# A change to a kernel

A Trainium2 kernel in Tile. Each change is traced through the code before it is run; then its result is given, and at the end why.

## The inputs

From the reference program:

~~~python
D_MODEL = 1024
BATCH = 1
SEQ = 256
DEPTH = 2
N_HEADS = 16
HEAD_DIM = D_MODEL // N_HEADS
D_FF = ((8 * D_MODEL // 3 + 127) // 128) * 128
CONV_WIDTH = 3
CHUNK = 64
Q_BLOCK = 128
N_A_LAYERS = DEPTH // 2
N_B_LAYERS = DEPTH - N_A_LAYERS
RMS_EPS = 1e-6
FORGET_BIAS = 3.0
N_MIXERS = 2
N_POOL_LAYERS = (DEPTH + N_MIXERS - 1) // N_MIXERS
N_MLA_LAYERS = DEPTH // N_MIXERS
EXPAND = 2
POOL_WIDTH = EXPAND * D_MODEL
POOL_WINDOWS = (2, 4, 8, 16)
N_POOL_GROUPS = len(POOL_WINDOWS)
POOL_GROUP = POOL_WIDTH // N_POOL_GROUPS
QK_NOPE_DIM = 128
QK_ROPE_DIM = 64
QK_HEAD_DIM = QK_NOPE_DIM + QK_ROPE_DIM
V_HEAD_DIM = 128
Q_LORA_RANK = 384
KV_LORA_RANK = 256
MLA_WIDTH = N_HEADS * V_HEAD_DIM
MLA_IN_WIDTH = Q_LORA_RANK + KV_LORA_RANK + QK_ROPE_DIM + MLA_WIDTH
ROPE_THETA = 10000.0
EPS = 1e-6
_drawn_inputs = setup_inputs
def setup_inputs(seed=0):
    out = dict(first_inputs(seed))
    for name, value in second_inputs(seed + 1).items():
        if name != "x":
            out[name + "_2"] = value
    return out
def setup_inputs(seed=0):
    import zlib
    import numpy as np
    out = dict(_drawn_inputs(seed))
    spreads = {}
    factors = {'pool_norm_2': 8.0,
     'pool_scale_2': 8.0,
     'mla_norm_2': 8.0,
     'mla_q_norm_2': 22.293,
     'mla_kv_norm_2': 25.73,
     'final_norm_2': 7.694}
    for name, (base, spread) in spreads.items():
        noise = np.random.default_rng([zlib.crc32(name.encode()), seed]).standard_normal(out[name].shape)
        drawn = base * np.exp(spread * noise) if base else spread * noise
        out[name] = __import__('jax').numpy.asarray(drawn.astype(out[name].dtype))
    for name, factor in factors.items():
        out[name] = (out[name] * factor).astype(out[name].dtype)
    return out
~~~

## The kernel

This version passes the check below. Parts that the changes do not touch are left out, as marked.

~~~python
from contextlib import ExitStack
import concourse.bass as bass
import concourse.tile as tile
from concourse import mybir
from concourse._compat import with_exitstack
F32 = mybir.dt.float32
F32R = mybir.dt.float32r
BF16 = mybir.dt.bfloat16
I32 = mybir.dt.int32
AF = mybir.ActivationFunctionType
ALU = mybir.AluOpType
PSUM = bass.MemoryType.PSUM
P = 128
S = 256
NT = S // P
D = 1024
KD = D // P
H = 16
DFF = 2816
NF = DFF // P
PW = 2048
EPS = 1e-6
NEG = -3.0e38
RAWW = 2048
TW = 1024
L3 = 384
WBUFS = 8
RAWB = 3
NLE_SET = 6
@with_exitstack
def tile_net(ctx: ExitStack, tc: tile.TileContext, t, out):
# ... lines 32 to 34 left out
    cst = ctx.enter_context(tc.tile_pool(name="cst", bufs=1))
    rawp = ctx.enter_context(tc.tile_pool(name="rawp", bufs=RAWB))
    whp = ctx.enter_context(tc.tile_pool(name="whp", bufs=WBUFS))
    wlp = ctx.enter_context(tc.tile_pool(name="wlp", bufs=WBUFS))
    gp = ctx.enter_context(tc.tile_pool(name="gp", bufs=3))
    nat = ctx.enter_context(tc.tile_pool(name="nat", bufs=2))
    jk = ctx.enter_context(tc.tile_pool(name="jk", bufs=1))
    sm = ctx.enter_context(tc.tile_pool(name="sm", bufs=4))
    atp = ctx.enter_context(tc.tile_pool(name="atp", bufs=1))
    pacc = ctx.enter_context(tc.tile_pool(name="pacc", bufs=4, space=PSUM))
    pmm = ctx.enter_context(tc.tile_pool(name="pmm", bufs=4, space=PSUM))
    def hi_copy(hi, src, scale=1.0):
        act.activation(out=hi, in_=src, func=AF.Copy, scale=scale)
    def lo_sub(lo, src, hi, scale=None, eng=None):
        if scale is None:
            (eng or dve).tensor_tensor(out=lo, in0=src, in1=hi.bitcast(F32), op=ALU.subtract)
        else:
            dve.scalar_tensor_tensor(out=lo, in0=src, scalar=scale, in1=hi.bitcast(F32),
                                     op0=ALU.mult, op1=ALU.subtract)
    def split(hi, lo, src, scale=None):
        hi_copy(hi, src, 1.0 if scale is None else scale)
        lo_sub(lo, src, hi, scale)
    def mm3(ps, l, r, first, last):
        pe.matmul(ps, lhsT=l[0], rhs=r[0], start=first, stop=False)
        pe.matmul(ps, lhsT=l[0], rhs=r[1], start=False, stop=False)
        pe.matmul(ps, lhsT=l[1], rhs=r[0], start=False, stop=last)
    def mm3s(ps, ls, rs, first, last):
        n = len(ls)
        for m in range(n):
            pe.matmul(ps, lhsT=ls[m][0], rhs=rs[m][0], start=first and m == 0, stop=False)
            pe.matmul(ps, lhsT=ls[m][0], rhs=rs[m][1], start=False, stop=False)
        for m in range(n):
            pe.matmul(ps, lhsT=ls[m][1], rhs=rs[m][0], start=False, stop=last and m == n - 1)
    def acc_tile(name):
        return pacc.tile([P, 512], F32, tag="acc", name=name)
    def acc_pair(name):
        return [acc_tile(name + str(n)) for n in range(2)]
    def mm_tile(name):
        return pmm.tile([P, 512], F32, tag="mm", name=name)
    def tok(i):
        return slice(i * P, (i + 1) * P)
    def table_set(i):
        act.add_instruction(mybir.InstLoadActFuncSet(
            act_func_set_id=i, name=nc.get_next_instruction_name()))
    specs, parts = [], []
    def add_w(view, by, uses=1, need=None, scale=None, tw=TW):
        a, b = view.shape[1], view.shape[2]
        if by == "k":
# ... lines 83 to 93 left out
        return len(specs) - 1
    def cols(w, c0, n, by="c", uses=1, scale=None):
        return add_w(w[:, c0:c0 + n].rearrange("(k p) c -> p k c", p=P), by, uses, scale=scale)
    def rows(w, k0, n, uses=NT, need=None, tw=TW):
        return add_w(w[k0 * P:(k0 + n) * P, :].rearrange("(k p) c -> p k c", p=P), "k", uses, need,
                     tw=tw)
    loaded, forced = {}, []
    nxt = dict(load=0, hi=0, lo=0)
    def load_w(upto):
        while nxt["load"] <= min(upto, len(specs) - 1):
            v = specs[nxt["load"]][0]
            raw = rawp.tile([P, RAWW], F32, tag="raw", name="raw")
# ... lines 106 to 115 left out
    def bg_hi():
# ... lines 117 to 121 left out
        k0, k1, c0, c1 = q["cut"]
        for nm, pl_ in (("wh", whp), ("wl", wlp)):
            w = pl_.tile([P, TW], F32R, tag=nm, name=nm)
# ... lines 125 to 129 left out
    def bg_lo():
        while nxt["lo"] < nxt["hi"]:
            n = nxt["lo"]
            q = parts[n]
            lo_sub(q["wl"], q.pop("raw"), q["wh"], q["scale"])
            nxt["lo"] += 1
            if n == specs[q["chunk"]][1][-1]:
                load_w(q["chunk"] + RAWB)
    def bg(m=1):
        for _ in range(m):
            bg_lo()
            if not bg_hi():
                break
        bg_lo()
    def get_w(i):
        def at(k, c0, n):
            for m in specs[i][1]:
                q = parts[m]
# ... lines 148 to 158 left out
        return at
    def add_v(w, c0):
        return [[rows(w[:, c0 + 512 * n:c0 + 512 * (n + 1)], 4 * c, 4, tw=512 if len(specs) < 2 else TW)
                 for c in range(2)] for n in range(2)]
    w_qkv = t["sb_w_qkv"][0]
    W = {}
# ... lines 165 to 169 left out
    DOWN = list(range(2, NF)) + list(range(2))
    def add_ffn(l):
        wu, wd = t["w_up"][l], t["w_down"][l]
        for c in range(NF // 2):
            by = ("k", NT) if c < 1 else ("c", 1)
            W["up_g", l, c] = cols(wu, 256 * c, 256, *by)
            W["up_u", l, c] = cols(wu, DFF + 256 * c, 256, *by)
        for f in DOWN[::2]:
            W["down", l, f // 2] = rows(wd, f, 2)
# ... lines 179 to 182 left out
    for c in range(4):
        W["fx_q", c] = cols(t["fox_w_q"][0], 256 * c, 256, scale=0.125)
        W["fx_k", c] = cols(w_kvf, 256 * c, 256)
    W["fx_o"] = [rows(t["fox_w_o"][0], 2 * c, 2) for c in range(4)]
    add_ffn(1)
    wpi = t["pool_w_in_2"][0]
    def add_pool(nm, g, c):
        by = ("k", NT) if nm == "p_u" and g == 0 else ("c", 1)
        W[nm, g, c] = cols(wpi, (0 if nm == "p_u" else PW) + 512 * g + 256 * c, 256, *by)
    def add_pool_o(g):
        W["p_o", g] = [rows(t["pool_w_out_2"][0], 4 * g + 2 * c, 2) for c in range(2)]
    def add_pool_g(g):
        W["p_g", g] = add_w(t["pool_w_group_2"][0, g].rearrange("(k p) c -> p k c", p=P), "k")
# ... lines 196 to 213 left out
    def add_mz(g):
        for c in range(2 * g, 2 * g + 2):
            W["m_z", c] = cols(wmi, 704 + 256 * c, 256)
# ... lines 217 to 224 left out
    def get_rows(idx, n=2):
        at = [get_w(i) for i in idx]
        return lambda k, c0, m: at[k // n](k % n, c0, m)
    h = cst.tile([P, NT, D], F32, name="h")
    def load_x(i):
        for n in range(2):
            s_ = slice(512 * n, 512 * n + 512)
            nc.sync.dma_start(out=h[:, i, s_], in_=t["x"][0, tok(i), s_])
    load_x(0)
    def gain(name, idx=None, eng=None):
        g = gp.tile([P, D], F32, tag="g", name="g")
        src = t[name][idx] if idx is not None else t[name]
        n = src.shape[0]
        (eng or nc.sync).dma_start(out=g[:, :n], in_=src.unsqueeze(0).to_broadcast([P, n]))
        return g
    g_pre = gain("sb_pre_g", 0)
    load_w(RAWB - 1)
    ident = cst.tile([P, P], F32, name="ident")
    pool.memset(ident, 0.0)
    pool.affine_select(out=ident, in_=ident, pattern=[[-1, P]], compare_op=ALU.not_equal,
                       fill=1.0, base=0, channel_multiplier=1)
    epsc = cst.tile([P, 2], F32, name="epsc")
    pool.memset(epsc[:, 0:1], EPS)
    pool.memset(epsc[:, 1:2], -0.5)
    cosT = cst.tile([P, NT, 64], F32, name="cosT")
    sinT = cst.tile([P, NT, 64], F32, name="sinT")
    def mean_sq(srcs, n):
        ss = sm.tile([P, 2], F32, tag="ss", name="ss")
        for j, x in enumerate(srcs):
            junk = jk.tile([P, 512], BF16, tag="junk", name="junk")
            act.activation(out=junk[:, :x.shape[1]], in_=x, func=AF.Square, scale=float(n) ** -0.5,
                           accum_out=ss[:, j:j + 1])
        return ss[:, 0:len(srcs)]
    def rstd_of(ss, tag="rstd"):
        r = sm.tile([P, 1], F32, tag=tag, name="rstd")
        s0 = ss[:, 0:1]
        pool.tensor_tensor(out=s0, in0=s0, in1=epsc[:, 0:1], op=ALU.add)
        if ss.shape[1] == 2:
            pool.tensor_tensor(out=s0, in0=s0, in1=ss[:, 1:2], op=ALU.add)
        pool.tensor_tensor(out=r, in0=s0, in1=epsc[:, 1:2], op=ALU.pow)
        return r
    def transpose_split(src, dst, i, nb):
        for b in range(0, nb, 4):
            m = min(4, nb - b)
            ps = mm_tile("psT")
            for j in range(m):
                pe.transpose(ps[:, tok(j)], src[:, tok(b + j)], ident)
            pv = ps[:, 0:m * P].rearrange("p (k c) -> p k c", k=m)
            split(dst[0][:, b:b + m, tok(i)], dst[1][:, b:b + m, tok(i)], pv)
    HALF = [slice(n * 512, (n + 1) * 512) for n in range(2)]
    def scaled(i, r, g):
        a = nat.tile([P, D], F32, tag="a", name="a")
        for s_ in HALF:
            dve.scalar_tensor_tensor(out=a[:, s_], in0=h[:, i, s_], scalar=r, in1=g[:, s_],
                                     op0=ALU.mult, op1=ALU.mult)
        return a
    def norm_pre(i, g):
        ss = mean_sq([h[:, i, s_] for s_ in HALF], D)
        bg_lo()
        r = rstd_of(ss, "rn")
        return scaled(i, r, g), r
    def post_add(i, acc, g):
        ss = mean_sq(acc, D)
        y = nat.tile([P, D], F32, tag="a", name="y")
        for n, s_ in enumerate(HALF):
            dve.tensor_tensor(out=y[:, s_], in0=acc[n], in1=g[:, s_], op=ALU.mult)
        r = rstd_of(ss)
        def add():
            for s_ in HALF:
                dve.scalar_tensor_tensor(out=h[:, i, s_], in0=y[:, s_], scalar=r,
                                         in1=h[:, i, s_], op0=ALU.mult, op1=ALU.add)
        return add
    def plain_add(i, acc):
        for n, s_ in enumerate(HALF):
            dve.tensor_tensor(out=h[:, i, s_], in0=acc[n], in1=h[:, i, s_], op=ALU.add)
        return lambda: None
    def new_aT():
        return (atp.tile([P, KD, S], F32R, tag="aTh", name="aTh"),
                atp.tile([P, KD, S], F32R, tag="aTl", name="aTl"))
    def proj_A(ps, aT, w, c0, nk, m=P):
        for k in range(nk):
            mm3(ps, w(k, c0, m), (aT[0][:, k, :], aT[1][:, k, :]), k == 0, k == nk - 1)
    def out_rows(acc, i, oT, w, ks, first, last, by_half=False, hook=None, at=0):
        steps = [(j, n) for j in range(len(ks)) for n in range(2)]
        if by_half:
            steps = [(j, n) for n in range(2) for j in range(len(ks))]
        for m, (j, n) in enumerate(steps):
            if hook is not None and m == at:
                hook()
            ko, kw = ks[j]
# ... lines 315 to 317 left out
            l = (o[0][:, ko, tok(i)], o[1][:, ko, tok(i)])
            mm3(acc[n], l, w(kw, n * 512, 512), first and j == 0,
                last and j == len(ks) - 1)
    def nat_start(aT, views, hook):
        at = [get_w(v) for v in views]
        res = []
        for i in range(NT):
            acc = acc_tile("accS")
            for c in range(2):
                for k in range(0, KD, 4):
# ... lines 328 to 333 left out
            x = nat.tile([P, D], F32, tag="a", name="xs")
            act.activation(out=x[:, 0:512], in_=acc, func=AF.Copy)
            res.append(x)
            bg(4)
        return res
    def values_all(xT, views, vv, hooks, mixed=False):
        for n in range(2):
            w = get_rows(views[n], 4)
# ... lines 342 to 345 left out
            for i, k in steps:
                if k == 0:
                    acc[i] = acc_tile("accV")
                if (n, i, k) in hooks:
                    hooks[n, i, k]()
# ... lines 351 to 357 left out
                if (n, i, KD) in hooks:
                    hooks[n, i, KD]()
                split(vv[0][:, i, HALF[n]], vv[1][:, i, HALF[n]], acc[i])
                if n == i == 0:
                    bg(2)
    def nat_T(ps, xs, c):
        for i in range(NT):
            pe.transpose(ps[:, tok(i)], xs[i][:, tok(c)], ident)
    def edge(tail0, tail1, acc, add, g, dst):
        tail0()
# ... lines 368 to 378 left out
    def attention(s0, s1, s2, s3, post, w_ids, oT, g_post, dst, hook, late, acc0_tile):
# ... lines 380 to 394 left out
        acc0 = [acc0_tile(f"accO{n}") for n in range(2)]
        out_rows(acc0, 0, oT, wo, K8[0:4], True, False)
        s3(KD - 3)
        s2(KD - 2)
        s1(KD - 1)
        post(KD - 1)
        acc1 = acc_pair("accO")
        out_rows(acc0, 0, oT, wo, K8[4:5], False, False)
        out_rows(acc1, 1, oT, wo, K8[0:3], True, False)
        s3(KD - 2)
        s2(KD - 1)
        post(KD)
        out_rows(acc0, 0, oT, wo, K8[5:7], False, False)
        bg(1)
        s3(KD - 1)
        out_rows(acc1, 1, oT, wo, K8[3:4], False, False)
        bg(1)
        return edge(lambda: out_rows(acc0, 0, oT, wo, K8[7:8], False, True),
                    lambda: out_rows(acc1, 1, oT, wo, K8[4:8], False, True),
                    (acc0, acc1), lambda i, a: post_add(i, a, g_post), g_next, dst)[0]
    def heads_out(p, vv, pr, oT):
        po = mm_tile("po")
        f = tok(p)
        pj = po.rearrange("p (j t) -> p j t", j=2)
        mm3(pj, (vv[0][:, 0, f], vv[1][:, 0, f]), [x[:, :, 0:256] for x in pr], True, False)
        mm3(pj[:, :, P:256], (vv[0][:, 1, f], vv[1][:, 1, f]), [x[:, :, 256:L3] for x in pr],
            False, True)
        rs = [slice(64 * j, 64 * j + 64) for j in range(2)]
        for j, r in enumerate(rs):
            hi_copy(oT[0][r, p, :], po[r, 256 * j:256 * j + 256])
        for j, r in enumerate(rs):
            lo_sub(oT[1][r, p, :], po[r, 256 * j:256 * j + 256], oT[0][r, p, :])
    conv = [cst.tile([P, 176], F32, name=f"conv{l}") for l in range(2)]
    pscale = cst.tile([P, 16], F32, name="pscale")
    def load_params(ld):
        for l in range(2):
            taps = t["conv_w"][l].rearrange("w (n p) -> (w n) p", p=P)
            bias = t["conv_b"][l].rearrange("(n p) -> n p", p=P)
            la = ld.tile([88, P], F32, name=f"la{l}")
            lb = ld.tile([88, P], F32, name=f"lb{l}")
            nc.sync.dma_start(out=la, in_=taps[0:88, :])
            nc.sync.dma_start(out=lb[0:44, :], in_=taps[88:132, :])
            nc.sync.dma_start(out=lb[44:88, :], in_=bias)
            ps = mm_tile("psc")
            pe.transpose(ps[:, 0:88], la, ident[0:88, 0:88])
            pe.transpose(ps[:, 88:176], lb, ident[0:88, 0:88])
            dve.tensor_copy(conv[l], ps[:, 0:176])
        la = ld.tile([16, P], F32, name="lp")
        nc.sync.dma_start(out=la, in_=t["pool_scale_2"][0].rearrange("(n p) -> n p", p=P))
        ps = mm_tile("psc")
        pe.transpose(ps[:, 0:16], la, ident[0:16, 0:16])
        dve.tensor_copy(pscale, ps[:, 0:16])
    K8 = [(k, k) for k in range(KD)]
# ... lines 448 to 450 left out
    for _ in range(24):
        pe.transpose(warm[:, 0:P], ident, ident)
    a0 = norm_pre(0, g_pre)[0]
    bg(2)
# ... lines 455 to 460 left out
    with tc.tile_pool(name="sb", bufs=2) as sb, tc.tile_pool(name="sbv", bufs=1) as sbv:
        vv = [sbv.tile([P, NT, D], F32R, name=n) for n in ("vh", "vl")]
        oT = [sbv.tile([P, KD, S], F32R, name=n) for n in ("oTh", "oTl")]
        g_post = gain("sb_post_g", 0)
        values_all(aT, W["sb_v"], vv, {
            (0, 0, KD): lambda: transpose_split(a1, aT, 1, KD)})
        tmp0 = sbv.tile([P, P], F32, name="tmp0")
        ntri = sbv.tile([P, P], F32R, name="ntri")
        nones = sbv.tile([P, P], F32R, name="nones")
        pool.memset(tmp0, -1.0)
        dve.tensor_copy(nones, tmp0)
        pool.affine_select(out=tmp0, in_=tmp0, pattern=[[-1, P]], compare_op=ALU.is_ge,
                           fill=0.0, base=0, channel_multiplier=1)
        dve.tensor_copy(ntri, tmp0)
        st = {}
        def s0(p):
            if p % 2 == 0:
                st["w"] = get_w(W["sb_q", p // 2]), get_w(W["sb_k", p // 2])
            ps = mm_tile("psq")
            proj_A(ps[:, 0:256], aT, st["w"][0], (p % 2) * P, KD)
            proj_A(ps[:, 256:512], aT, st["w"][1], (p % 2) * P, KD)
            qh = sb.tile([P, 512], F32R, tag="qkh", name="qkh")
            ql = sb.tile([P, 512], F32R, tag="qkl", name="qkl")
            split(qh, ql, ps)
            st["qk", p] = qh, ql
        def diag_mask(x):
            dg = x.rearrange("p (a b) -> p a b", a=3)[:, 0:3:2, :]
            pool.affine_select(out=dg, in_=dg, pattern=[[0, 2], [1, P]], compare_op=ALU.is_gt,
                               fill=0.0, base=0, channel_multiplier=-1)
        def s1(p):
            qh, ql = st.pop(("qk", p))
            zt = [acc_tile("z") for j in range(2)]
            for a, c0, n, t0 in ((0, 0, 256, 0), (1, 256, P, P)):
                for m, (x, y) in enumerate(((qh, qh), (qh, ql), (ql, qh))):
                    for j in range(2):
                        r = slice(64 * j, 64 * j + 64)
                        pe.matmul(zt[j][:, c0:c0 + n], lhsT=x[r, 256 + a * P:256 + (a + 1) * P],
                                  rhs=y[r, t0:t0 + n], start=a + m == 0, stop=a + m == 3)
            zs = [z[:, 0:L3] for z in zt]
            e = [sb.tile([P, L3], F32, tag=f"e{j}", name="e", bufs=1) for j in range(2)]
            nlk = [sb.tile([P, L3], F32, tag="nlk", name="nlk") for j in range(2)]
            nh = [sb.tile([P, L3], F32R, tag=f"nh{j}", name="nh", bufs=1) for j in range(2)]
            nl = [sb.tile([P, L3], F32R, tag=f"nl{j}", name="nl", bufs=1) for j in range(2)]
            for j in range(2):
                act.activation(out=e[j], in_=zs[j], func=AF.Abs)
            for j in range(2):
                act.activation(out=e[j], in_=e[j], func=AF.Exp, scale=-1.0)
            for j in range(2):
                act.activation(out=e[j], in_=e[j], func=AF.Ln, bias=1.0)
            for j in range(2):
                dve.scalar_tensor_tensor(out=nlk[j], in0=zs[j], scalar=0.0, in1=e[j],
                                         op0=ALU.max, op1=ALU.add)
                diag_mask(nlk[j])
            st["z", p] = zt, nh, nl, nlk
        def s2(p):
            zt, nh, nl, _ = st.pop(("z", p))
            for j in range(2):
                for x in (nh[j], nl[j]):
                    pe.matmul(zt[j][:, 0:L3], lhsT=ntri, rhs=x, start=False, stop=x is nl[j],
                              skip_group_check=True)
                for x in (nh[j], nl[j]):
                    pe.matmul(zt[j][:, P:2 * P], lhsT=nones, rhs=x[:, 256:L3], start=False,
                              stop=x is nl[j], skip_group_check=True)
            pt = sb.tile([P, 2, L3], F32, tag="pt", name="pt", bufs=1)
            for j in range(2):
                act.activation(out=pt[:, j, :], in_=zt[j][:, 0:L3], func=AF.Exp)
            for j in range(2):
                diag_mask(pt[:, j, :])
            st["pt", p] = pt
        def post(p):
            if p >= 1:
                ph = sb.tile([P, 2, L3], F32R, tag="ph", name="ph", bufs=1)
                pl = sb.tile([P, 2, L3], F32R, tag="pl", name="pl", bufs=1)
                split(ph, pl, st.pop(("pt", p - 1)))
                st["p", p - 1] = ph, pl
            if p < KD:
                _, nh, nl, nlk = st["z", p]
                for j in range(2):
                    split(nh[j], nl[j], nlk[j])
                bg(2)
        def s3(p):
            heads_out(p, vv, st.pop(("p", p)), oT)
        aT2 = new_aT()
        with tc.tile_pool(name="ld", bufs=1) as ld:
            a1 = attention(s0, s1, s2, s3, post, W["sb_o"], oT, g_post, aT2,
                           lambda: load_params(ld), lambda: gain("ffn_pre_g", 0), mm_tile)
        aT = aT2
    TAIL = 4
    def ffn(l, aT, a1, late, dst):
        cp = conv[l]
        with tc.tile_pool(name=f"ff{l}", bufs=3) as ff, tc.tile_pool(name=f"fg{l}", bufs=1) as fg:
            gT = [fg.tile([P, NF, S], F32R, name=n) for n in ("gh", "gl")]
            def conv_gate(f, ps):
                y = ff.tile([P, 2, S], F32, tag="yc", name="yc")
                for u in range(2):
                    q = u * NF + f
                    act.activation(out=y[:, u, :], in_=ps[:, u * S:(u + 1) * S],
                                   func=AF.Identity, bias=cp[:, 132 + q:133 + q],
                                   scale=cp[:, 88 + q:89 + q])
                for u in range(2):
                    q = u * NF + f
                    for d in (1, 2):
                        w = cp[:, 88 - 44 * d + q:89 - 44 * d + q]
# ... lines 564 to 567 left out
                    if u == 0:
                        act.activation(out=y[:, 0, :], in_=y[:, 0, :], func=AF.Gelu_apprx_tanh)
                bg_hi()
                dve.tensor_tensor(out=y[:, 1, :], in0=y[:, 0, :], in1=y[:, 1, :], op=ALU.mult)
                bg_lo()
                split(gT[0][:, f, :], gT[1][:, f, :], y[:, 1, :])
                bg(1)
            xs = nat_start(aT, [W["up_g", l, 0], W["up_u", l, 0]], lambda: transpose_split(a1, aT, 1, KD))
# ... lines 576 to 600 left out
            tail = [(f, f) for f in DOWN[NF - TAIL:]]
            w = lambda f, c0, n: wd[f // 2](f % 2, c0, n)
            return edge(lambda: out_rows(acc[0], 0, gT, w, tail, False, True, by_half=True),
                        lambda: out_rows(acc[1], 1, gT, w, tail, False, True),
                        acc, lambda i, a: post_add(i, a, g_post), g, dst)
    def causal_mask(m):
        pool.memset(m, 0.0)
        pool.affine_select(out=m, in_=m, pattern=[[-1, S]], compare_op=ALU.is_ge, fill=NEG, base=P,
                           channel_multiplier=1)
    def softmax(pl_, zts, cmask, scale, bias=None, bufs=1, ahead=1):
        seg = ((0, 0, P), (1, P, L3))
        J = range(len(zts))
        pt = [pl_.tile([P, L3], F32, tag=f"pt{j}", name="pt", bufs=bufs) for j in J]
        mx, nb, rs = [[sm.tile([P, 2], F32, tag=nm, name=nm) for j in J] for nm in ("mx", "nb", "rs")]
        for j in J:
            for b, c0, c1 in seg:
                dve.tensor_tensor_reduce(out=pt[j][:, c0:c1], in0=zts[j][:, c0:c1],
                                         in1=cmask[:, S - (c1 - c0):S], scale=1.0,
                                         scalar=-3.4e38, op0=ALU.add, op1=ALU.max,
                                         accum_out=mx[j][:, b:b + 1])
            if bias is None:
                dve.tensor_scalar(out=nb[j], in0=mx[j], scalar1=-scale, scalar2=None, op0=ALU.mult)
            else:
                dve.tensor_tensor(out=mx[j], in0=mx[j], in1=bias[j], op=ALU.add)
                dve.tensor_tensor(out=nb[j], in0=bias[j], in1=mx[j], op=ALU.subtract)
        bg_hi()
        for j in J:
            for b, c0, c1 in seg:
                act.activation(out=pt[j][:, c0:c1], in_=pt[j][:, c0:c1], func=AF.Exp,
                               bias=nb[j][:, b:b + 1], scale=scale, accum_out=rs[j][:, b:b + 1])
        bg_lo()
        for j in J:
            dve.reciprocal(rs[j], rs[j])
            for b, c0, c1 in seg:
                dve.tensor_scalar(out=pt[j][:, c0:c1], in0=pt[j][:, c0:c1],
                                  scalar1=rs[j][:, b:b + 1], scalar2=None, op0=ALU.mult)
        bg(ahead)
        return pt
    def prob_T(pt):
        ps = mm_tile("pT")
        for b in range(3):
            pe.transpose(ps[:, tok(b)], pt[:, tok(b)], ident)
        return ps[:, 0:L3]
    with tc.tile_pool(name="fxa", bufs=1) as fxa:
        sT = new_aT()
        fT = [fxa.tile([P, KD, S], F32R, name=n) for n in ("fTh", "fTl")]
        a1, rn = ffn(0, aT, a1, lambda: (gain("ffn_post_g", 0), gain("kv_norm_g")), sT)
        table_set(NLE_SET)
        with tc.tile_pool(name="fx", bufs=2) as fx, tc.tile_pool(name="fxv", bufs=1) as fxv:
            vv = [fxv.tile([P, NT, D], F32R, name=n) for n in ("vh", "vl")]
            oT = [fxv.tile([P, KD, S], F32R, name=n) for n in ("oTh", "oTl")]
            g_a = gain("fox_pre_g", 0)
            af = {}
            def scale_a(i):
                af[i] = scaled(i, rn[i], g_a)
            values_all(sT, W["fx_v"], vv, {
                (0, 0, KD): lambda: transpose_split(a1, sT, 1, KD),
                (0, 1, 2): lambda: scale_a(0), (0, 1, 4): lambda: scale_a(1),
# ... lines 659 to 661 left out
            cmask = fxv.tile([P, S], F32, name="cmask")
            causal_mask(cmask)
            F2 = fxv.tile([P, S], F32R, name="F2")
            fct = fxv.tile([P, H, NT], F32, name="fct")
            sel = fxv.tile([P, H], F32R, name="sel")
# ... lines 667 to 669 left out
            gates = nat.tile([P, D], F32, tag="a", name="gates")
            fy, fe, fc = [gates[0:H, S * n:S * (n + 1)] for n in range(3)]
            bf = sm.tile([H, 1], F32, tag="bf", name="bf", bufs=1)
            nc.sync.dma_start(out=bf, in_=t["b_f"].rearrange("(h o) -> h o", o=1))
            dve.tensor_scalar(out=fy, in0=psf[0:H, 0:S], scalar1=bf, scalar2=None, op0=ALU.add)
            act.activation(out=fe, in_=fy, func=AF.Abs)
            act.activation(out=fe, in_=fe, func=AF.Exp, scale=-1.0)
            act.activation(out=fe, in_=fe, func=AF.Ln, bias=1.0)
            dve.scalar_tensor_tensor(out=fy, in0=fy, scalar=0.0, in1=fe, op0=ALU.min,
                                     op1=ALU.subtract)
            pool.memset(fe, 1.0)
            dve.tensor_tensor_scan(out=fc, data0=fe, data1=fy, initial=0.0, op0=ALU.mult,
                                   op1=ALU.add)
            pool.memset(F2.bitcast(F32), 0.0)
            for b in (0, 64):
                hi_copy(F2[b:b + H, :], fc)
                lo_sub(F2[b + 32:b + 32 + H, :], fc, F2[0:H, :])
            sel0 = fxv.tile([P, H], F32, name="sel0")
            pool.memset(sel0, 0.0)
            for b in (0, 32, 64, 96):
                pool.affine_select(out=sel0, in_=sel0, pattern=[[-1, H]],
                                   compare_op=ALU.not_equal, fill=-1.0, base=-b,
                                   channel_multiplier=1)
            dve.tensor_copy(sel, sel0)
            def gates_T():
                for i in range(NT):
                    ps = mm_tile("psft")
                    pe.transpose(ps[:, 0:H], fc[:, tok(i)], ident[0:H, 0:H])
                    dve.tensor_copy(fct[:, :, i], ps[:, 0:H])
            st = {}
            def f0(p):
                if p % 2 == 0:
                    st["w"] = get_w(W["fx_q", p // 2]), get_w(W["fx_k", p // 2])
                ps = mm_tile("psq")
                proj_A(ps[:, 0:256], fT, st["w"][0], (p % 2) * P, KD)
                proj_A(ps[:, 256:512], sT, st["w"][1], (p % 2) * P, KD)
                qh = fx.tile([P, 512], F32R, tag="qkh", name="qkh")
                ql = fx.tile([P, 512], F32R, tag="qkl", name="qkl")
                split(qh, ql, ps)
                st["qk", p] = qh, ql
            def f1(p):
                qh, ql = st.pop(("qk", p))
                zt = [acc_tile("z") for j in range(2)]
                for c0, n, t0 in ((0, P, 0), (P, S, P)):
                    for x, y in ((qh, qh), (qh, ql), (ql, qh)):
                        for j in range(2):
                            r = slice(64 * j, 64 * j + 64)
                            pe.matmul(zt[j][:, c0:c0 + n], lhsT=x[r, t0:t0 + P],
                                      rhs=y[r, 256:256 + n], start=(x is qh and y is qh), stop=False)
                    for j in range(2):
                        r = slice(64 * j, 64 * j + 64)
                        hd = 2 * p + j
                        pe.matmul(zt[j][:, c0:c0 + n], lhsT=sel[r, hd:hd + 1].to_broadcast([64, P]),
                                  rhs=F2[r, 0:n], start=False, stop=True)
                st["pt", p] = softmax(fx, zt, cmask, 1.0, [fct[:, 2 * p + j, :] for j in range(2)])
            def f2(p):
                ph = fx.tile([P, 2, L3], F32R, tag="ph", name="ph", bufs=1)
                pl = fx.tile([P, 2, L3], F32R, tag="pl", name="pl", bufs=1)
                for j, pt in enumerate(st.pop(("pt", p))):
                    split(ph[:, j, :], pl[:, j, :], prob_T(pt))
                st["p", p] = ph, pl
            def f3(p):
                heads_out(p, vv, st.pop(("p", p)), oT)
            aT = new_aT()
            a1 = attention(f0, f1, f2, f3, lambda p: bg(1), W["fx_o"], oT, g_post, aT, gates_T,
                           lambda: gain("ffn_pre_g", 1), acc_tile)
    pT = new_aT()
    a1 = ffn(1, aT, a1, lambda: (gain("ffn_post_g", 1), gain("pool_norm_2", 0)), pT)[0]
    aT = pT
    with tc.tile_pool(name="pl", bufs=2) as pl_, tc.tile_pool(name="plc", bufs=1) as plc:
        rc = plc.tile([P, 16], F32, name="rc")
        rci = plc.tile([P, 16], I32, name="rci")
        pool.iota(rci, pattern=[[1, 16]], base=1, channel_multiplier=0)
        dve.tensor_copy(rc, rci)
        dve.reciprocal(rc, rc)
        st = {}
        def evac(dst, ps, c, func):
            act.activation(out=dst[:, 2 * c:2 * c + 2, :],
                           in_=ps.rearrange("p (a b) -> p a b", a=2), func=func)
        def tiles(g):
            st["us", g] = pl_.tile([P, 4, S], F32, tag="us", name="us")
            st["zs", g] = pl_.tile([P, 4, S], F32, tag="zs", name="zs")
        def proj(nm, g, c):
            w = get_w(W[nm, g, c])
            ps = mm_tile("psu")
            for pp in range(2):
                proj_A(ps[:, pp * S:(pp + 1) * S], aT, w, pp * P, KD)
                bg(2 - pp)
            if nm == "p_u":
                evac(st["us", g], ps, c, AF.Copy)
            else:
                evac(st["zs", g], ps, c, AF.Silu)
        def from_nat(c):
            ps = mm_tile("psn")
            for pp in range(2):
                nat_T(ps[:, pp * S:(pp + 1) * S], xs, 2 * c + pp)
            evac(st["us", 0], ps, c, AF.Copy)
        def windows(us, win):
            sa = pl_.tile([P, 4, S], F32, tag="sa", name="sa", bufs=1)
            sb_ = pl_.tile([P, 4, S], F32, tag="sb_", name="sb_", bufs=1)
# ... lines 770 to 786 left out
            ph = pl_.tile([P, 4, S], F32R, tag="ph", name="ph")
            pl = pl_.tile([P, 4, S], F32R, tag="pl", name="pl")
            split(ph, pl, po_)
            return ph, pl
        def pooled(g):
            st["pl", g] = windows(st.pop(("us", g)), 2 << g)
        def group(g):
            wg = get_w(W["p_g", g])
            pT_, zs = st.pop(("pl", g)), st.pop(("zs", g))
            yT = [pl_.tile([P, 4, S], F32R, tag=n, name=n) for n in ("yh", "yl")]
            for c in range(2):
# ... lines 798 to 801 left out
                for pp in range(2):
                    f = 2 * c + pp
                    y = zs[:, f, :]
                    q = 4 * g + f
                    dve.scalar_tensor_tensor(out=y, in0=ps[:, pp * S:(pp + 1) * S],
                                             scalar=pscale[:, q:q + 1], in1=y,
                                             op0=ALU.mult, op1=ALU.mult)
                    split(yT[0][:, f, :], yT[1][:, f, :], y)
                bg(3)
            st["y", g] = yT
# ... lines 812 to 827 left out
        def out_g(g, first, ks):
            wo = get_rows(W["p_o", g])
            for k in ks:
                for i in range(NT):
                    out_rows(acc[i], i, st["y", g], wo, [(k, k)], first and k == 0, False)
                bg(2)
# ... lines 834 to 847 left out
        k4 = [(k, k) for k in range(4)]
        a1, _ = edge(lambda: out_rows(acc[0], 0, st["y", 3], wo, k4, False, True, by_half=True),
                     lambda: out_rows(acc[1], 1, st["y", 3], wo, k4, False, True),
                     acc, plain_add, g_pre, mT)
        aT = mT
    with tc.tile_pool(name="ml", bufs=2) as ml, tc.tile_pool(name="mlc", bufs=1) as mlc:
        gq = gain("mla_q_norm_2", 0)
        gkv = gain("mla_kv_norm_2", 0)
        cmask = mlc.tile([P, S], F32, name="cmask")
        causal_mask(cmask)
        qT = [mlc.tile([P, 3, S], F32R, name=n) for n in ("qTh", "qTl")]
        kT = [mlc.tile([P, 2, S], F32R, name=n) for n in ("kTh", "kTl")]
        rT = [mlc.tile([P, 1, S], F32R, name=n) for n in ("rTh", "rTl")]
        def rope(dst, src, i0, i1, nh):
            sh = [P, i1 - i0, nh, 64]
            cs, sn = [x[:, i0:i1, :].unsqueeze(2).to_broadcast(sh) for x in (cosT, sinT)]
            m = ml.tile([P, 512], F32, tag="m2", name="m2", bufs=1)
            m = m[:, 0:(i1 - i0) * nh * 64].rearrange("p (i a b) -> p i a b", i=i1 - i0, a=nh)
            lo, hi = slice(0, 32), slice(32, 64)
            dve.tensor_tensor(out=dst, in0=src, in1=cs, op=ALU.mult)
            for x, y in ((lo, hi), (hi, lo)):
                dve.tensor_tensor(out=m[:, :, :, x], in0=src[:, :, :, y], in1=sn[:, :, :, x], op=ALU.mult)
            (pool if nh > 1 else dve).tensor_tensor(out=dst, in0=dst, in1=m, op=ALU.add)
        wla, wlb = get_rows(W["m_la"], 4), get_rows(W["m_lb"], 6)
        lats = [nat.tile([P, D], F32, tag="a", name="lat") for i in range(NT)]
        sq, sk, acc_a, acc_b = {}, {}, {}, {}
        def lat_mm(acc, i, w, n, k0, k1):
            ks = range(k0, k1)
            mm3s(acc[:, 0:n], [(aT[0][:, x, tok(i)], aT[1][:, x, tok(i)]) for x in ks],
                 [w(x, 0, n) for x in ks], k0 == 0, k1 == KD)
        def lat_a(i):
            acc_a[i] = acc_tile("accL")
            lat_mm(acc_a[i], i, wla, 384, 0, 4)
            lat_mm(acc_a[i], i, wla, 384, 4, 8)
            sq[i] = mean_sq([acc_a[i][:, 0:384]], 384)
        def lat_b(i, k0, k1):
            if k0 == 0:
                acc_b[i] = acc_tile("accL")
            lat_mm(acc_b[i], i, wlb, 320, k0, k1)
            if k1 == KD:
                sk[i] = mean_sq([acc_b[i][:, 0:256]], 256)
        def lat_norm(i):
            lat, ql, kl, kr = lats[i], acc_a[i][:, 0:384], acc_b[i][:, 0:256], acc_b[i][:, 256:320]
            rq, rk = rstd_of(sq[i]), rstd_of(sk[i])
            dve.scalar_tensor_tensor(out=lat[:, 0:384], in0=ql, scalar=rq, in1=gq[:, 0:384],
                                     op0=ALU.mult, op1=ALU.mult)
            dve.scalar_tensor_tensor(out=lat[:, 384:640], in0=kl, scalar=rk, in1=gkv[:, 0:256],
                                     op0=ALU.mult, op1=ALU.mult)
            rope(lat[:, 640:704].rearrange("p (i a b) -> p i a b", i=1, a=1),
                 kr.rearrange("p (i a b) -> p i a b", i=1, a=1), i, i + 1, 1)
            dve.tensor_copy(lat[:, 704:768], lat[:, 640:704])
        def lat_T(i):
            transpose_split(lats[i][:, 0:384], qT, i, 3)
            transpose_split(lats[i][:, 384:640], kT, i, 2)
            transpose_split(lats[i][:, 640:768], rT, i, 1)
        st = {}
        SC = 192.0 ** -0.5
        def z_tile(g):
            st["zs", g] = ml.tile([P, 4, S], F32, tag="zs", name="zs")
        def z_proj(g, f, m=1):
            c = f // 2
            if f % 2 == 0:
                st["wz"] = get_w(W["m_z", 2 * g + c])
                st["psz"] = acc_tile("psz") if g == 1 else mm_tile("psz")
            ps = st["psz"]
            proj_A(ps[:, f % 2 * S:(f % 2 + 1) * S], aT, st["wz"], f % 2 * P, KD)
            bg(m)
            if f % 2:
                act.activation(out=st["zs", g][:, 2 * c:2 * c + 2, :],
                               in_=ps.rearrange("p (a b) -> p a b", a=2), func=AF.Silu)
        def q_rope(g):
            wq = st["wq", g] = get_rows(W["m_q", g])
            st["wkv", g] = get_w(W["m_kv", g])
            qr = nat.tile([P, D], F32, tag="a", name="qr")
            st["qr", g] = qr[:, 0:512].rearrange("p (i a b) -> p i a b", i=NT, a=4)
            psr = mm_tile("psr").rearrange("p (i a b) -> p i a b", i=NT, a=4)
            for i in range(NT):
                for k in range(3):
                    r = [x.rearrange("p (a b) -> p a b", a=4)[:, :, 128:192] for x in wq(k, 0, 768)]
                    mm3(psr[:, i], (qT[0][:, k, tok(i)], qT[1][:, k, tok(i)]), r, k == 0, k == 2)
            st["psr"] = psr
        def rope_q(g):
            rope(st["qr", g], st["psr"], 0, NT, 4)
        def qk(g, hh):
            ps = mm_tile("psq")
            proj_A(ps[:, 0:S], qT, st["wq", g], hh * 192, 3)
            proj_A(ps[:, S:2 * S], kT, st["wkv", g], hh * 256, 2)
            qh = ml.tile([P, 512], F32R, tag="qkh", name="qkh", bufs=4)
            ql = ml.tile([P, 512], F32R, tag="qkl", name="qkl", bufs=4)
            split(qh, ql, ps)
            st["qk", g, hh] = qh, ql
        def rope_T(g):
            qr = st.pop(("qr", g))
            pst = mm_tile("pst")
            rq = [ml.tile([P, 2, S], F32R, tag=n, name=n, bufs=1) for n in ("rq0", "rq1")]
            for i in range(NT):
                for a in range(2):
                    pe.transpose(pst[:, a * S + i * P:a * S + (i + 1) * P],
                                 qr[:, i, 2 * a:2 * a + 2, :].rearrange("p a b -> p (a b)"), ident)
            ps = pst.rearrange("p (a b) -> p a b", a=2)
            rs = [slice(64 * j, 64 * j + 64) for j in range(2)]
            for j in range(2):
                hi_copy(rq[j][rs[j]], ps[rs[j]])
# ... lines 951 to 953 left out
        def logits(g, a):
            rq = st["rq", g]
            zt = [acc_tile("z") for j in range(2)]
            for c0, n, t0 in ((0, P, 0), (P, S, P)):
                for j in range(2):
                    qh, ql = st["qk", g, 2 * a + j]
                    mm3(zt[j][:, c0:c0 + n], (qh[:, t0:t0 + P], ql[:, t0:t0 + P]),
                        (qh[:, S:S + n], ql[:, S:S + n]), True, False)
                for j in range(2):
                    r = slice(64 * j, 64 * j + 64)
                    pe.matmul(zt[j][:, c0:c0 + n], lhsT=rq[j][:, a, t0:t0 + P],
                              rhs=rT[0][:, 0, 0:n], start=False, stop=False)
                    pe.matmul(zt[j][:, c0:c0 + n], lhsT=rq[j][r, a, t0:t0 + P],
                              rhs=rT[1][r, 0, 0:n], start=False, stop=True)
            st["pt", g, a] = softmax(ml, zt, cmask, SC, bufs=2, ahead=1 if g or not a else 0)
        def values(g):
            wkv = st.pop(("wkv", g))
            v = [ml.tile([P, NT, 512], F32R, tag=n, name=n, bufs=1) for n in ("vh", "vl")]
# ... lines 972 to 980 left out
            st["y", g] = [ml.tile([P, 4, S], F32R, tag=n, name=n, bufs=1) for n in ("yh", "yl")]
        def p_T(g, hh):
            ph = ml.tile([P, L3], F32R, tag="ph", name="ph")
            pl = ml.tile([P, L3], F32R, tag="pl", name="pl")
            split(ph, pl, prob_T(st["pt", g, hh // 2][hh % 2]))
            st["ph", g, hh] = ph, pl
        def pv(g, hh):
            v, yT, zs = st["v", g], st["y", g], st["zs", g]
            ph, pl = st.pop(("ph", g, hh))
            po = mm_tile("po")
            f = tok(hh)
            mm3(po[:, 0:S], (v[0][:, 0, f], v[1][:, 0, f]), (ph[:, 0:S], pl[:, 0:S]), True, False)
            mm3(po[:, P:S], (v[0][:, 1, f], v[1][:, 1, f]), (ph[:, S:L3], pl[:, S:L3]), False, True)
            y = zs[:, hh, :]
            dve.tensor_tensor(out=y, in0=po[:, 0:S], in1=y, op=ALU.mult)
            hi_copy(yT[0][:, hh, :], y)
            return lambda: lo_sub(yT[1][:, hh, :], y, yT[0][:, hh, :], eng=pool)
        def out_part(g, i, ks, by_half=False):
            if i == 0 and ks[0] == 0:
                st["wo"] = get_rows(W["m_o", g])
            if ks[0] == 0:
                st["acc", i] = acc_pair("accO")
            out_rows(st["acc", i], i, st["y", g], st["wo"], [(k, k) for k in ks], ks[0] == 0,
                     ks[-1] == 3, by_half=by_half)
            bg(len(ks) - 2)
            return lambda: plain_add(i, st["acc", i])
        def last_norm(i):
            ss = mean_sq([h[:, i, s_] for s_ in HALF], D)
            y = nat.tile([P, D], F32, tag="a", name="y")
            for s_ in HALF:
                dve.tensor_tensor(out=y[:, s_], in0=h[:, i, s_], in1=g_fin[:, s_], op=ALU.mult)
            r = rstd_of(ss)
            act.activation(out=y[:, HALF[0]], in_=y[:, HALF[0]], func=AF.Copy, scale=r)
            dve.tensor_scalar(out=y[:, HALF[1]], in0=y[:, HALF[1]], scalar1=r, scalar2=None,
                              op0=ALU.mult)
            for s_ in HALF:
                nc.sync.dma_start(out=out[0, tok(i), s_], in_=y[:, s_])
# ... lines 1018 to 1094 left out
def _pieces(value, bits):
    import math
    parts = []
    for b in bits:
        e = math.frexp(value)[1]
        q = 2.0 ** (e - b)
        p = round(value / q) * q
        parts.append(p)
        value -= p
    parts.append(value)
    return parts
def rope_tables(tc, mlc, positions, cosT, sinT):
# ... lines 1107 to 1111 left out
    pi_ = mlc.tile([P, NT], I32, name="rp_i")
    for i in range(NT):
        pool.dma_start(out=pi_[:, i:i + 1], in_=positions[0, i * P:(i + 1) * P].rearrange("(p o) -> p o", o=1))
    pf = mlc.tile([P, NT], F32, name="rp_f")
    dve.tensor_copy(pf, pi_)
    inv = mlc.tile([P, 32], F32, name="rp_inv")
# ... lines 1118 to 1122 left out
    def new():
        return mlc.tile([P, n], F32, tag=f"rp{next(names) % 6}", name="rp_t")
    ang = mlc.tile([P, n], F32, name="rp_ang")
# ... lines 1126 to 1128 left out
    MAGIC = 1.5 * 2.0 ** 23
    C = 2.0 * math.pi
    def rnd(src, scale):
        q = new()
        dve.tensor_scalar(out=q, in0=src, scalar1=scale, scalar2=None, op0=ALU.mult)
        dve.tensor_scalar(out=q, in0=q, scalar1=MAGIC, scalar2=None, op0=ALU.add)
        dve.tensor_scalar(out=q, in0=q, scalar1=-MAGIC, scalar2=None, op0=ALU.add)
        return q
    def take(dst, k, c):
        m = new()
        dve.tensor_scalar(out=m, in0=k, scalar1=float(c), scalar2=None, op0=ALU.mult)
        dve.tensor_tensor(out=dst, in0=dst, in1=m, op=ALU.subtract)
    n1 = mlc.tile([P, n], F32, name="rp_n1")
# ... lines 1142 to 1145 left out
    low = mlc.tile([P, n], F32, name="rp_low")
# ... lines 1147 to 1149 left out
    n2 = mlc.tile([P, n], F32, name="rp_n2")
# ... lines 1151 to 1158 left out
    def tab(x):
        return x.rearrange("p (i b) -> p i b", i=NT)
# ... lines 1161 to 1167 left out
_INS = ["x", "sb_pre_g", "sb_w_qkv", "sb_w_o", "sb_post_g", "kv_norm_g", "w_kvf", "b_f",
# ... lines 1169 to 1172 left out
def kernel(**inputs):
# ... lines 1174 to 1178 left out
    for name in _INS:
        a = _np.ascontiguousarray(inputs[name])
        arrays[f"in_{name}_dram"] = a
        args[name] = nc.dram_tensor(f"in_{name}_dram", a.shape, mybir.dt.from_np(a.dtype),
                                    kind="ExternalInput").ap()
    o = nc.dram_tensor("out_0_dram", (1, S, D), F32, kind="ExternalOutput").ap()
# ... lines 1185 to 1189 left out
~~~

## The check

Each version is built for the chip and then run in the instruction-level simulator with its race detector on. The run must end, and the outputs must be finite and agree with the reference within bounds. A version can fail by a data race, a semaphore race, a deadlock, NaN or inf, wrong values, a read of memory that it has not written, or a refusal by the build. The simulator fills memory that was never written with NaN and refuses most reads of bytes that still belong to an earlier tile. Tile gives a tile its slot at its first write; tiles of one tag take their slots in the order in which the code first writes them, while other ready work may be reordered; a deadlock over slots is found when the kernel is built.

## Change 1, to the kernel above

~~~diff
--- before.py
+++ after.py
@@ -416,8 +416,8 @@
         po = mm_tile("po")
         f = tok(p)
         pj = po.rearrange("p (j t) -> p j t", j=2)
-        mm3(pj, (vv[0][:, 0, f], vv[1][:, 0, f]), [x[:, :, 0:256] for x in pr], True, False)
-        mm3(pj[:, :, P:256], (vv[0][:, 1, f], vv[1][:, 1, f]), [x[:, :, 256:L3] for x in pr],
+        mm3(pj, (vv[0][:, 0, f], vv[1][:, 0, f]), [x[0] for x in pr], True, False)
+        mm3(pj[:, :, P:256], (vv[0][:, 1, f], vv[1][:, 1, f]), [x[1] for x in pr],
             False, True)
         rs = [slice(64 * j, 64 * j + 64) for j in range(2)]
         for j, r in enumerate(rs):
@@ -483,60 +483,60 @@
             ql = sb.tile([P, 512], F32R, tag="qkl", name="qkl")
             split(qh, ql, ps)
             st["qk", p] = qh, ql
+        A, B = slice(0, 512), slice(512, 768)
+        def by_head(x):
+            return x.rearrange("p (j c) -> p j c", j=2)
         def diag_mask(x):
-            dg = x.rearrange("p (a b) -> p a b", a=3)[:, 0:3:2, :]
-            pool.affine_select(out=dg, in_=dg, pattern=[[0, 2], [1, P]], compare_op=ALU.is_gt,
-                               fill=0.0, base=0, channel_multiplier=-1)
+            for y in (by_head(x[:, A])[:, :, 0:P], by_head(x[:, B])):
+                pool.affine_select(out=y, in_=y, pattern=[[0, 2], [1, P]], compare_op=ALU.is_gt,
+                                   fill=0.0, base=0, channel_multiplier=-1)
         def s1(p):
             qh, ql = st.pop(("qk", p))
-            zt = [acc_tile("z") for j in range(2)]
-            for a, c0, n, t0 in ((0, 0, 256, 0), (1, 256, P, P)):
+            zt = [acc_tile("z") for _ in range(2)]
+            for a, n in ((0, 256), (1, P)):
                 for m, (x, y) in enumerate(((qh, qh), (qh, ql), (ql, qh))):
                     for j in range(2):
                         r = slice(64 * j, 64 * j + 64)
-                        pe.matmul(zt[j][:, c0:c0 + n], lhsT=x[r, 256 + a * P:256 + (a + 1) * P],
-                                  rhs=y[r, t0:t0 + n], start=a + m == 0, stop=a + m == 3)
-            zs = [z[:, 0:L3] for z in zt]
-            e = [sb.tile([P, L3], F32, tag=f"e{j}", name="e", bufs=1) for j in range(2)]
-            nlk = [sb.tile([P, L3], F32, tag="nlk", name="nlk") for j in range(2)]
-            nh = [sb.tile([P, L3], F32R, tag=f"nh{j}", name="nh", bufs=1) for j in range(2)]
-            nl = [sb.tile([P, L3], F32R, tag=f"nl{j}", name="nl", bufs=1) for j in range(2)]
-            for j in range(2):
-                act.activation(out=e[j], in_=zs[j], func=AF.Abs)
-            for j in range(2):
-                act.activation(out=e[j], in_=e[j], func=AF.Exp, scale=-1.0)
-            for j in range(2):
-                act.activation(out=e[j], in_=e[j], func=AF.Ln, bias=1.0)
-            for j in range(2):
-                dve.scalar_tensor_tensor(out=nlk[j], in0=zs[j], scalar=0.0, in1=e[j],
+                        pe.matmul(zt[a][:, n * j:n * j + n], lhsT=x[r, 256 + a * P:256 + (a + 1) * P],
+                                  rhs=y[r, a * P:256], start=m + j == 0, stop=m == 2)
+            zs = (zt[0], zt[1][:, 0:256])
+            e = sb.tile([P, 768], F32, tag="e", name="e", bufs=1)
+            nlk = sb.tile([P, 768], F32, tag="nlk", name="nlk", bufs=1)
+            nh = sb.tile([P, 768], F32R, tag="nh", name="nh", bufs=1)
+            nl = sb.tile([P, 768], F32R, tag="nl", name="nl", bufs=1)
+            for x, c in zip(zs, (A, B)):
+                act.activation(out=e[:, c], in_=x, func=AF.Abs)
+            act.activation(out=e, in_=e, func=AF.Exp, scale=-1.0)
+            act.activation(out=e, in_=e, func=AF.Ln, bias=1.0)
+            for x, c in zip(zs, (A, B)):
+                dve.scalar_tensor_tensor(out=nlk[:, c], in0=x, scalar=0.0, in1=e[:, c],
                                          op0=ALU.max, op1=ALU.add)
-                diag_mask(nlk[j])
-            st["z", p] = zt, nh, nl, nlk
+            diag_mask(nlk)
+            st["z", p] = zs, nh, nl, nlk
         def s2(p):
-            zt, nh, nl, _ = st.pop(("z", p))
-            for j in range(2):
-                for x in (nh[j], nl[j]):
-                    pe.matmul(zt[j][:, 0:L3], lhsT=ntri, rhs=x, start=False, stop=x is nl[j],
-                              skip_group_check=True)
-                for x in (nh[j], nl[j]):
-                    pe.matmul(zt[j][:, P:2 * P], lhsT=nones, rhs=x[:, 256:L3], start=False,
-                              stop=x is nl[j], skip_group_check=True)
-            pt = sb.tile([P, 2, L3], F32, tag="pt", name="pt", bufs=1)
-            for j in range(2):
-                act.activation(out=pt[:, j, :], in_=zt[j][:, 0:L3], func=AF.Exp)
-            for j in range(2):
-                diag_mask(pt[:, j, :])
+            zs, nh, nl, _ = st.pop(("z", p))
+            for x in (nh, nl):
+                last = x is nl
+                pe.matmul(zs[0], lhsT=ntri, rhs=x[:, A], start=False, stop=last,
+                          skip_group_check=True)
+                pe.matmul(by_head(zs[0])[:, :, P:256], lhsT=nones, rhs=by_head(x[:, B]),
+                          start=False, stop=last, skip_group_check=True)
+                pe.matmul(zs[1], lhsT=ntri, rhs=x[:, B], start=False, stop=last,
+                          skip_group_check=True)
+            pt = sb.tile([P, 768], F32, tag="pt", name="pt", bufs=1)
+            for x, c in zip(zs, (A, B)):
+                act.activation(out=pt[:, c], in_=x, func=AF.Exp)
+            diag_mask(pt)
             st["pt", p] = pt
         def post(p):
             if p >= 1:
-                ph = sb.tile([P, 2, L3], F32R, tag="ph", name="ph", bufs=1)
-                pl = sb.tile([P, 2, L3], F32R, tag="pl", name="pl", bufs=1)
+                ph = sb.tile([P, 768], F32R, tag="ph", name="ph", bufs=1)
+                pl = sb.tile([P, 768], F32R, tag="pl", name="pl", bufs=1)
                 split(ph, pl, st.pop(("pt", p - 1)))
-                st["p", p - 1] = ph, pl
+                st["p", p - 1] = [(by_head(x[:, A]), by_head(x[:, B])) for x in (ph, pl)]
             if p < KD:
                 _, nh, nl, nlk = st["z", p]
-                for j in range(2):
-                    split(nh[j], nl[j], nlk[j])
+                split(nh, nl, nlk)
                 bg(2)
         def s3(p):
             heads_out(p, vv, st.pop(("p", p)), oT)
@@ -727,7 +727,7 @@
                 pl = fx.tile([P, 2, L3], F32R, tag="pl", name="pl", bufs=1)
                 for j, pt in enumerate(st.pop(("pt", p))):
                     split(ph[:, j, :], pl[:, j, :], prob_T(pt))
-                st["p", p] = ph, pl
+                st["p", p] = [(x[:, :, 0:256], x[:, :, 256:L3]) for x in (ph, pl)]
             def f3(p):
                 heads_out(p, vv, st.pop(("p", p)), oT)
             aT = new_aT()
~~~

### Trace

1. The hunks.
- `heads_out`: the two `rhs` operands become `x[0]` and `x[1]` of each entry of `pr`.
- `diag_mask` now takes a [P, 768] tile. It makes two `affine_select` calls, on `by_head(x[:, A])[:, :, 0:P]` and `by_head(x[:, B])`.
- `s1`: the two `acc` tiles `zt[0]` and `zt[1]` are indexed by key block `a` instead of head `j`. Head `j` writes columns `n*j : n*j+n`. `start=m + j == 0`, `stop=m == 2`. Tags `e`, `nlk`, `nh` and `nl` become [P, 768] with `bufs=1`.
- `s2`: three matmuls per operand, into `zs[0]`, a strided view of `zs[0]`, and `zs[1]`. `pt` becomes [P, 768].
- `post`: `ph` and `pl` become [P, 768], with one `split(nh, nl, nlk)`. `st["p", p-1]` holds view pairs.
- `f2`: stores slice pairs of the old [P, 2, L3] tiles.

2. Do the views given to `heads_out` match what it took before?
- From `f2`, `x[0]` is `x[:, :, 0:256]` and `x[1]` is `x[:, :, 256:L3]`, the same slices as before.
- From `post`, `x[0]` is [P, 2, 256] and `x[1]` is [P, 2, 128].
- The outputs `pj` and `pj[:, :, P:256]` are [P, 2, 256] and [P, 2, 128]. In `mm3`, `r[0]` comes from `ph` and `r[1]` from `pl`. Shapes and roles agree.

3. The `s1` loop by hand. `qh` holds q in columns 0:256 and k in 256:512. Head 0 is on partitions 0:64 and head 1 on 64:128.
- a=0, m=0, j=0: out `zt[0][:, 0:256]`, `lhsT=qh[0:64, 256:384]`, `rhs=qh[0:64, 0:256]`, start True.
- a=0, m=0, j=1: out `zt[0][:, 256:512]`, `lhsT=qh[64:128, 256:384]`, `rhs=qh[64:128, 0:256]`, start False.
- a=0, m=1 and m=2 repeat the same alternation with start False. Stop is True on both at m=2.
- a=1, m=0, j=0: out `zt[1][:, 0:128]`, `lhsT=qh[0:64, 384:512]`, `rhs=qh[0:64, 128:256]`, start True.
- a=1, m=2, j=1, the last: out `zt[1][:, 128:256]`, `lhsT=ql[64:128, 384:512]`, `rhs=qh[64:128, 128:256]`.
- `rhs=y[r, a * P:256]` is 256 wide for a=0 and 128 wide for a=1, equal to `n`. The largest column is 512, inside one bank.

4. Does head 1, with no start of its own, add onto stale data? The Trainium skill, "PSUM — Partial Sum Buffer", states that a first matmul clears the written-bits of the whole 2 KiB bank on the quadrants it writes, and that a later matmul overwrites where the bit is clear. The first matmul has 128 stationary columns, so it covers all four quadrants. Head 1's columns are disjoint from head 0's, so its m=0 matmul overwrites. No second start hits either bank before `s2`, so the `start=False` matmuls in `s2` find set bits and add. In issue order the arithmetic is right.

5. Which part of the array do the neighbouring matmuls use, and which bank do they write?
- The inner loop is `for j in range(2): r = slice(64 * j, 64 * j + 64)`.
- The Trainium skill, "TensorE: Matmul & The Clock Gate", states that the row position of a tile comes from the start partition of `lhsT` and `rhs`. It also states that matmuls in different row groups run concurrently, starting a few nanoseconds apart and ending in program order.
- So j=0 is the row tile at 0 and j=1 is the row tile at 64. Both have K=64, and they are adjacent in the queue.
- Before the change the output was `zt[j][...]`: two live tiles, so each row tile had its own bank.
- After the change the output is `zt[a][:, n * j:n * j + n]`. For fixed `a`, both row tiles write the same tile. `acc_tile` is [P, 512] F32, exactly one bank, and both outputs span partitions 0 to 127.
- The two writes therefore share the bank and all four quadrants, and differ only in columns.

6. Is there anything that keeps those two writes apart?
- The same PSUM page warns that different row tiles may not access one bank at the same time, and that software must synchronise them. A different address in the same bank and quadrant still collides. Two TensorE writes from different row tiles raised error 1004 at four or more fp32 columns per matmul. Here the widths are 256 and 128.
- Ending in program order does not prevent overlap in time.
- Under Tile, two TensorE instructions get queue order only. Its bank tracking serialises pairs on two different engines.
- The loop body has only `pe.matmul`, with no wait or other instruction between j=0 and j=1.
- For p=0, a=0, m=0, both read `qh`, which `split(qh, ql, ps)` wrote. One wait serves both, and the second issues straight after the first.
- The pattern repeats six times per bank, for every p from 0 to 7.
- Finding: an unordered pair of writes into one PSUM bank from different row tiles, at the first `s1`.

7. The `s2` matmuls. `ntri` and `nones` are [P, P], so these use the full array and there is no row tiling.
- The suffix sum over keys lands on A (512 wide) and on B (256 wide).
- The cross term adds the column sums of block B to `by_head(zs[0])[:, :, P:256]`, columns 128:256 and 384:512. These are queries 128 to 255 of each head, as `zt[j][:, P:2 * P]` was before.
- The strided output form is the one `heads_out` uses, and it stays inside the bank. The sums match the old ones up to rounding order.

8. The mask. The old view took blocks 0 and 2 of each head: keys 0:128 against queries 0:128, and keys 128:256 against queries 128:256. The new views are A columns 0:128 and 256:384, and B columns 512:640 and 640:768. Those are the same four blocks. Each view is [P, 2, 128], which fits `pattern=[[0, 2], [1, P]]`, and both are in SBUF, as GpSimd needs.

9. First reads and slots.
- `e[:, A]` and `e[:, B]` are both written by Abs before the whole-tile Exp. `nlk` and `pt` are likewise written in full.
- `zt[1][:, 256:512]` is never written and never read.
- `nlk` has one slot, last read by `split(nh, nl, nlk)` in `post(p)`. The printed tail runs `s1(KD - 1)` then `post(KD - 1)`. Before, two tiles per `s1` filled both slots, so the lifetime is unchanged.
- `nh` and `nl` are read in `s2(KD - 2)`, ahead of their next write in `post(KD - 1)`.
- The main loop of `attention` is left out.
- SBUF is unchanged: each group is 3072 bytes per partition, as 2 × 1536 was. `acc` still takes two tiles per `s1`.

10. Weighing. Values, shapes, slots and space close. A fault stands: adjacent matmuls from row tiles 0 and 64 now write one bank with only queue order between them. It is structural and is met at p=0. The open point is where it is reported, since the group flags (`stop=m == 2` twice per bank, head 1 without start) or the shared bank could be refused at build. The printed lines show no such refusal. The forecast is a PSUM bank conflict, reported as a data race.

Verdict before the run: it fails with a data race (chance of passing: 15 in 100).

### Result

The version failed with a data race.

~~~text
PsumBankConflict: PSUM bank conflict (core 0): PE WRITE(z_559) and the earlier PE WRITE(z_559) both use PSUM bank 0, partitions 0-31, and nothing orders them: the earlier instruction is PE instruction #238 and engine PE is only synchronized with PE instructions through #184. PSUM collision: two Tensor Engine matmuls from different row tiles (stationary operands at SBUF partitions 0 and 64, tiling mode 64x128) write the same PSUM bank quadrant (partitions 0-127 and 0-127) without ordering. The PE array runs different row tiles of one tiling mode concurrently; on trn2 this is NRT error 1004 (PSUM_COLLISION) at 4 or more fp32 columns per matmul and silently wrong sums at 1-2 columns.
Prior Instruction I-561 :  PE Matmult out=[dt.float32@z_559_set:[[512, 128], [1, 256]]] in=[dt.float32r@qkh_479_set:[[512, 64], [1, 256]], dt.float32r@qkh_479_set+256:[[512, 64], [1, 128]]] start_tensor_calc=True stop_tensor_calc=False tile_size=(64, 128) tile_position=(0, 0) 
Current Instruction I-562 :  PE Matmult out=[dt.float32@z_559_set+256:[[512, 128], [1, 256]]] in=[dt.float32r@qkh_479_set+32768:[[512, 64], [1, 256]], dt.float32r@qkh_479_set+33024:[[512, 64], [1, 128]]] start_tensor_calc=False stop_tensor_calc=False tile_size=(64, 128) tile_position=(64, 0) 
~~~

## Trying a fix

Steps 5 and 6 found it. I-561 and I-562 are the `j=0` and `j=1` matmuls at `a=0`, `m=0`: stationary partitions 0 and 64, both writing z_559 in bank 0, the second at element 256. PE is synchronized only through #184, while the earlier write is #238.

~~~diff
--- before.py
+++ after.py
@@ -494,11 +494,16 @@
             qh, ql = st.pop(("qk", p))
             zt = [acc_tile("z") for _ in range(2)]
-            for a, n in ((0, 256), (1, P)):
-                for m, (x, y) in enumerate(((qh, qh), (qh, ql), (ql, qh))):
-                    for j in range(2):
-                        r = slice(64 * j, 64 * j + 64)
-                        pe.matmul(zt[a][:, n * j:n * j + n], lhsT=x[r, 256 + a * P:256 + (a + 1) * P],
-                                  rhs=y[r, a * P:256], start=m + j == 0, stop=m == 2)
             zs = (zt[0], zt[1][:, 0:256])
+            bh = sb.tile([P, 512], F32R, tag="e", name="bh", bufs=1)
+            bl = sb.tile([P, 512], F32R, tag="nlk", name="bl", bufs=1)
+            for b, x in ((bh, qh), (bl, ql)):
+                pool.memset(b.bitcast(F32), 0.0)
+                for j in range(2):
+                    r = slice(64 * j, 64 * j + 64)
+                    dve.tensor_copy(b[r, 256 * j:256 * j + 256], x[r, 0:256].bitcast(F32))
+            for a in range(2):
+                for m, (x, y) in enumerate(((qh, bh), (qh, bl), (ql, bh))):
+                    pe.matmul(by_head(zs[a]), lhsT=x[:, 256 + a * P:256 + (a + 1) * P],
+                              rhs=by_head(y)[:, :, a * P:256], start=m == 0, stop=m == 2)
             e = sb.tile([P, 768], F32, tag="e", name="e", bufs=1)
             nlk = sb.tile([P, 768], F32, tag="nlk", name="nlk", bufs=1)
~~~

Each logit matmul now uses all 128 rows; zeros in `bh` and `bl` remove the other head's products, so no two row tiles share a bank and queue order suffices. The new tiles reuse the `e` and `nlk` slots, whose later tiles need these matmuls anyway, adding no space. The risks are F32R and F32 tiles sharing a tag, and a later fault that this abort hid. Chance of passing: 83 in 100.

The patched version passed the check.

The run confirms that the z-tile conflict is gone, that the values hold and that F32R and F32 tiles can share the tags; the patched version was not run on a chip. The patch cures the fault: both heads share one full-array matmul per key block and term. It gives up the concurrency of the two row tiles and adds two memsets and four copies per `s1`. The key-block layout stays.

## Why change 1 failed

The rule is in the message and in the Trainium skill, "PSUM — Partial Sum Buffer", which agree: different row tiles must not write one bank quadrant at once, even at disjoint columns.

A chip would be harmed too: that page reports error 1004 at four or more fp32 columns, and these writes are 256 wide (not run on a chip).

The trace in hindsight. Steps 5 and 6 decided it. Step 6 has one false count: "repeats six times per bank". Each bank takes six matmuls, which is three j=0/j=1 pairs; six pairs is the total per `s1`. The result settles step 10's doubt: the build accepted the group flags and the simulator reported the conflict. The passing run of the patched version bears out the values argued in steps 7 and 8, whose lines it keeps. It does not test step 4's case of head 1 without a start, since one matmul now writes both heads. Step 9's slot lifetimes rested partly on the left-out loop of `attention`; the patched version keeps `nlk` at `bufs=1` and passed.

To carry over. When a change regroups matmul outputs among PSUM tiles, compare the start partitions of the operands of matmuls that now share a tile. If they are different row tiles of one tiling mode (here 0 and 64 with K=64), their outputs meet in a 32-partition quadrant of one bank, and only queue order lies between them, disjoint columns do not make the sharing safe.
